# A change to a kernel

A Trainium2 kernel in raw Bass. Each change is traced through the code before it is run; then its result is given, and at the end why.

## The inputs

From the reference program:

~~~python
D_MODEL = 1024
BATCH = 1
SEQ = 512
DEPTH = 2
GRID_W = 64
CTX_LEN = 256
HEAD_DIM = 64
N_Q_HEADS = 8
N_KV_HEADS = 2
GQA_GROUP = N_Q_HEADS // N_KV_HEADS
ATTN_WIDTH = N_Q_HEADS * HEAD_DIM
KV_WIDTH = N_KV_HEADS * HEAD_DIM
CONV_GROUPS = 4
CONV_WIDTH = CONV_GROUPS * 64
CONV_K = 3
FOURIER_GROUPS = 4
FOURIER_GROUP_DIM = 64
FOURIER_WIDTH = FOURIER_GROUPS * FOURIER_GROUP_DIM
N_BRANCHES = 3
D_FF = 4 * D_MODEL
Q_BLOCK = 128
ROPE_THETA = 10000.0
ROPE_HALF = HEAD_DIM // 2
EPS = 1e-6
N_MOD = 6
OFF_B = 0
OFF_C = OFF_B + CONV_WIDTH
OFF_X = OFF_C + CONV_WIDTH
OFF_F = OFF_X + CONV_WIDTH
OFF_Q = OFF_F + FOURIER_WIDTH
OFF_K = OFF_Q + ATTN_WIDTH
OFF_V = OFF_K + KV_WIDTH
OFF_G = OFF_V + KV_WIDTH
IN_WIDTH = OFF_G + N_BRANCHES * D_MODEL
N_EVEN = (DEPTH + 1) // 2
N_ODD = DEPTH // 2
CONF_WIDTH = D_MODEL // 2
CONF_KERNEL = 31
LRU_WIDTH = D_MODEL // 2
LRU_HEADS = 8
LRU_HEAD_DIM = LRU_WIDTH // LRU_HEADS
LRU_CONV = 4
LRU_C = 8.0
AB_OUT = CONF_WIDTH + LRU_WIDTH
def setup_inputs(seed=0):
    out = dict(first_inputs(seed))
    for name, value in second_inputs(seed + 1).items():
        if name != "x":
            out[name + "_2"] = value
    return out
def setup_inputs(seed=0):
    import zlib
    import numpy as np
    out = dict(_drawn_inputs(seed))
    spreads = {}
    factors = {'ctx': 2.874,
     'g_q': 8.0,
     'g_k': 8.0,
     'conf_ln_b_2': 3.896,
     'lru_b_a_2': 22.341,
     'lru_b_x_2': 8.0}
    for name, (base, spread) in spreads.items():
        noise = np.random.default_rng([zlib.crc32(name.encode()), seed]).standard_normal(out[name].shape)
        drawn = base * np.exp(spread * noise) if base else spread * noise
        out[name] = __import__('jax').numpy.asarray(drawn.astype(out[name].dtype))
    for name, factor in factors.items():
        out[name] = (out[name] * factor).astype(out[name].dtype)
    return out
~~~

## The kernel

This version passes the check below. Parts that the changes do not touch are left out, as marked.

~~~python
import itertools
from contextlib import ExitStack
import numpy as np
import concourse.bass as bass
from concourse import mybir
F32 = mybir.dt.float32
F32R = mybir.dt.float32r
ALU = mybir.AluOpType
ACT = mybir.ActivationFunctionType
AX_X = mybir.AxisListType.X
P = 128
D = 1024
KB = D // P
SEQ = 512
CTX = 256
# ... lines 16 to 177 left out
    for kind, layer, stream, at in plan()[0]:
# ... lines 179 to 296 left out
        if self.i is not None and id(sem) in self.per:
# ... lines 298 to 312 left out
def build(nc, ws, vecs, mats, ropes, x_in, ctx_in, bv_in, out, upto=None):
# ... lines 314 to 317 left out
    with ExitStack() as stack:
# ... lines 319 to 326 left out
        xc = sb("xc", [P, KB, CTX])
        h_hi = sb("h_hi", [P, KB, SEQ], F32R)
        h_lo = sb("h_lo", [P, KB, SEQ], F32R)
        y_hi = sb("y_hi", [P, KB, SEQ], F32R)
        y_lo = sb("y_lo", [P, KB, SEQ], F32R)
        z = sb("z", [P, 16, SEQ])
        kv = sb("kv", [P, 12, SEQ], F32R)
        scr = sb("scr", [P, 4, SEQ])
        vec = sb("vec", [P, N_VCOL])
        mat = sb("mat", [P, 4 * P])
        mod = sb("mod", [P, DEPTH, N_MOD * KB, 2])
        gain = sb("gain", [P, DEPTH, 2, 2, KB])
        c_act = sb("c_act", [P, 16])
        c_wide = scr[:, 1, CTX:].rearrange("p (k c) -> p k c", k=KB)
        c_parts = sb("c_parts", [P, KB, 4], F32R)
        quad_pairs = sb("quad_pairs", [P, 8])
        mx = sb("mx", [P, 2, 4])
        p_sums = sb("p_sums", [P, 4, N_HEADS])
        small = sb("small", [P, 64])
        eps = sb("eps", [P, 1])
        decay = sb("decay", [P, 4])
        unused_root = sb("unused_root", [P, 1])
        unused_exp = sb("unused_exp", [P, 1])
        ones_r = sb("ones_r", [P, P], F32R)
        v_bias = sb("v_bias", [P, 8])
        o_bias = sb("o_bias", [P, 8])
        half_b = sb("half_b", [P, 8])
        half_ba = sb("half_ba", [P, 4])
        half_bx = sb("half_bx", [P, 4])
        half_decay = sb("half_decay", [P, 4])
        banks = stack.enter_context(nc.psum_tensor("bank4", [P, 4, SEQ], F32))
        bank = [banks[:, i, :] for i in range(4)]
        ring = stack.enter_context(nc.psum_tensor("ring", [P, R, SEQ], F32))
        ones, ident, head_ones, causal = (mat[:, i * P:(i + 1) * P] for i in range(4))
        kvf = kv[:, :, :].rearrange("p a b -> p (a b)")
        nk = SEQ + CTX
        k_pair = kvf[:, 0:2 * nk].rearrange("p (g k) -> p g k", g=2)
        v_pair = kvf[:, 4 * nk:6 * nk].rearrange("p (k g d) -> p k g d", k=KT_ALL, g=2)
        def prob_parts(stream, n):
            if stream == "ctx":
                both_ = y_hi[:, 4 + n % 2, :], y_lo[:, 4 + n % 2, :]
            elif n % 2:
                both_ = (two_flat(y, 4, 7) for y in (y_hi, y_lo))
            else:
                both_ = kvf[:, 2 * nk:4 * nk], kvf[:, 6 * nk:8 * nk]
            return tuple(y.rearrange("p (k q) -> p k q", q=CTX) for y in both_)
        def two_flat(buf, a, b):
            return buf[:, a:b, :].rearrange("p a b -> p (a b)")
        def probs(stream, n):
            if stream == "ctx":
                return z[:, 6 + 2 * (n % 2):8 + 2 * (n % 2), CTX:]
# ... lines 378 to 384 stand in the diff
            o = kv[:, 4 * b:4 * b + 4, :] if b < 3 else y_hi[:, 0:4, :]
            return o.bitcast(F32)
        gate_rows = slice(32, 40)
        row = (xv[gate_rows, 2, :], xv[gate_rows, 3, :])
        one_row = slice(0, 1)
        thr_row, den_row = xv[one_row, 2, :], xv[one_row, 3, :]
        def v_parts(y, h):
            return y[:, h // 4:8:2, h % 4 * P:(h % 4 + 1) * P]
        def row_of(h):
            return xv[:, h, :] if h < 2 else z[:, 8 + h, :] if h < 7 else z[:, 8, :]
        def head_out(h):
            return z[:, h // 2 + 4 * (h % 2), :]
        def v(name, i=0):
            return vec[:, VCOL[name][0] + i:VCOL[name][0] + i + 1]
        loaded = [sem(f"loaded{i}") for i in range(R)]
        s_mat = sem("matrices_loaded")
        s_in = sem("x_loaded")
        s_ctx = sem("ctx_loaded")
        s_rope = sem("rope_loaded")
        s_bv = sem("v_bias_loaded")
        w_hi_ready = sem("w_hi_ready")
        w_ready = sem("w_ready")
        tile_done = sem("tile_done")
        post = sem("post")
        evac = sem("evac")
        sq_ready = sem("sq_ready")
        ss_ready = sem("ss_ready")
        root_ready = sem("root_ready")
        t_ready = sem("t_ready")
        hi_ready = sem("hi_ready")
        lo_ready = sem("lo_ready")
        consts = sem("constants_ready")
        dve_own = sem("vector_own")
        act_own = sem("scalar_own")
        s_score = sem("scores_ready")
        s_max = sem("max_ready")
        s_turn = sem("probabilities_turned")
        s_p_hi = sem("probabilities_upper")
        s_sum = sem("value_halves_added")
        s_q = sem("q_ready")
        s_st = sem("scores_t_ready")
        s_exp = sem("exp_ready")
        s_p = sem("p_ready")
        s_pv = sem("pv_done")
        s_on = sem("o_read")
        s_recip = sem("reciprocals_ready")
        s_spread = sem("reciprocals_spread")
        s_vec = sem("vectors_loaded")
        s_silu = sem("conditions_activated")
        s_free = sem("scratch_free")
        s_qn = sem("q_normed")
# ... lines 436 to 442 left out
        s_gate_read = sem("fill_read_by_scalar")
# ... lines 444 to 519 left out
        s_out = sem("stored")
        block = stack.enter_context(nc.Block())
        def length(stream):
            return SEQ if stream == "main" else CTX
        def x_of(stream):
            return x if stream == "main" else xc
        def first_row(i):
            return ring[:, 2 * i, 0:2 * P]
        def first_rows(i):
            return scr[:, 3 - i, CTX:]
        def two_blocks(buf, b):
            return buf[:, b:b + 2, :].rearrange("p a b -> p (a b)")
        def first_tile(t):
            if t < R:
                return raw[:, t, :]
            if t in FIRST_AGAIN:
                return first_tile(FIRST_AGAIN[t])
            if t < 2 * R:
                return two_blocks(x, 2 * (t - R))
            return two_blocks(z, 2 * (t - 2 * R))
        def first_columns(i):
            return bank[2 + i][:, 0:2 * KB].rearrange("p (j q s) -> p q j s", j=2, s=2)
        bias_rows, bias_columns = scr[0:8, 1, 0:P], bank[2][:, 2 * KB:2 * KB + 8]
        xc_squares = z[:, 12:16, :].rearrange("p a b -> p (a b)")
        x_total = z[:, 0:2, CTX:]
        def x_square(k):
            return x_total if k == 0 else z[:, 2 + 2 * (k % 2):4 + 2 * (k % 2), CTX:]
        def summed(kind, layer, stream):
            return kind in ("roots", "norm2", "post_mix", "post_ffn") or (kind, layer) == ("pre_mix", 0)
        def first_roots(stream):
            return small[:, 56:60] if stream == "main" else small[:, 60:64]
        first_main = first_roots("main")
        CTX_BLOCKS = {**{56 + k: (k,) for k in range(6)}, 62: (6, 7)}
        CTX_LOWS = {**{57 + k: (k,) for k in range(5)}, 62: (5, 6), 63: (7,)}
        def ctx_normed(k):
            return z[:, k // 2 % 2, k % 2 * CTX:(k % 2 + 1) * CTX]
        def ctx_shift(k):
            return mod[:, 1, k:k + 1, 1:2].rearrange("p a b -> p (a b)")
        CTX_K, ctx_k_square = Z_B, z[:, Z_B + 1, :CTX]
        def summed_at(kind, layer, stream):
            return 0 if (kind, layer, stream) == ("roots", 0, "ctx") else 2
        root_cols, rstd_cols = small[:, 48:52], small[:, 52:56]
        def halves(ap):
            return ap.rearrange("p (g m) -> p g m", g=2)
        def by_parity(ap):
            return ap.rearrange("p (m g) -> p g m", g=2)
        def gate_out(i):
            m, branch = M_ORDER[i // 2], i % 2
            return scr[:, m % 2, :] if branch else z[:, m, :]
        def attn_gate(m):
            return z[:, 12 + m if m < 4 else 4 + m, :]
        class Fill:
# ... lines 572 to 577 stand in the diff
                    n[by] += 1
                    self.reader.append((by, n[by]))
                due = None
                for t, (kind, i) in enumerate(self.tiles):
                    if kind != "mod" or i % 2 == 0:
                        self.job.append(len(self.reader))
                        for _ in range(4 if kind == "branch" else 1):
                            job("dve" if kind == "branch" else "act")
                    else:
                        self.job.append(self.job[-1])
                    if due is not None and (kind == "gate" or t == len(self.tiles) - 1):
                        self.columns[t] = (due, len(self.reader))
                        job("dve")
                        due = None
                    if kind == "mod" and i % 8 == 7:
                        due = i // 8
                assert due is None
                self.n_act, self.n_dve = n["act"], n["dve"]
                cost = {"gate": 8 * 3 * self.T, "branch": 8 * 3 * self.T, "mod": 8 * 256}
                total = sum(cost[kind] for kind, _ in self.tiles)
                self.ends, at = [0], 0
                for t, (kind, _) in enumerate(self.tiles):
                    for k in range(8):
                        at += cost[kind] / 8
                        while len(self.ends) < shares and at >= total * len(self.ends) / shares:
                            self.ends.append(8 * t + k + 1)
                self.ends.append(8 * len(self.tiles))
                assert len(self.ends) == shares + 1
# ... lines 606 to 612 stand in the diff
                return self.four_rows(half // 4)[half % 4 * 32:half % 4 * 32 + 4, :]
        def tiles_of(stream):
            return 4 * N_HEADS if stream == "main" else N_HEADS
        def shares(stream):
            return 2 if stream == "main" else 3
        def fill_of(layer, stream, first):
            return Fill(layer, stream, first, shares(stream) * (tiles_of(stream) + 2))
        def branch_read(fl, pair_):
            t = fl.tiles.index(("branch", pair_))
            return fl.reader[fl.job[t] + 3][1]
        def rows_read(fl, half):
            t = fl.tiles.index(("mod", 2 * half))
            return fl.reader[fl.job[t]][1]
        def gate_read(fl, i):
            t = fl.tiles.index(("gate", i))
            return fl.reader[fl.job[t]][1]
        def fill_bank(h, i):
            job = 1 + 3 * h + (0 if h == 7 else i)
            return bank[2][:, :] if job % 2 else ring[:, 3, :]
        def turned_bank(h):
            return bank[2][:, :] if 3 * h % 2 else ring[:, 3, :]
        def head_root(n, w):
            return small[:, 8 * (n % 3):8 * (n % 3) + w]
        def head_rstd(n, w):
            return small[:, 24 + 8 * (n % 3):24 + 8 * (n % 3) + w]
        h_rstd = z[:, 10, :]
        def deferred(kind, layer):
            return 1 if kind == "ml_in" else 2 * layer
        scaled_before = (0, 2, 6)
        def projected(u):
            return scr[:, 0, :] if u == 0 else z[:, QK_ORDER[u - 1], :] if u < 9 else z[:, 15, :]
        def renormed(k):
            return z[:, (8, 9, 11)[k % 3], :]
        def first_raw(u):
            return z[:, 12 + u, :]
        def square_at(k, first, last=None):
            return scr[:, 2 if k == first else 3 if k == last else k % 2, :]
        def mod_weights(tile):
            b = 10 + 2 * (tile % MOD_BUFFERS)
            return z[:, b:b + 2, :].rearrange("p a b -> p (a b)")
        def mod_products(i, s):
            b = 2 + 2 * (2 * (i % 2) + s)
            return z[:, b:b + 2, :].rearrange("p a b -> p (a b)")
        def mod_sums(i, late=0):
            at0 = 16 * late
            return bank[2 + i % 2][:, at0:at0 + 2 * KB].rearrange("p (j s) -> p j s", s=2)
        def strip_sums(i, s):
            return bank[2 + i % 2][:, 2 * P * s:2 * P * (s + 1)]
        def strip_rows(i, s):
            return mod_products(i, s)[:, 0:2 * P]
        def turned_sums(i):
# ... lines 664 to 760 left out
        def _(act):
# ... lines 762 to 970 left out
            def query_key_parts(h, first=0, last=4):
# ... lines 972 to 974 left out
                parts = ((kv[s, b, :], q, 1.0), (kv[other, b, :], q, 1.0),
                         (kv[s, b + 2, :], k, HEAD ** -0.5), (kv[0:HEAD, b + 3, :], k, HEAD ** -0.5))
                for o, src, scale in parts[first:last]:
                    nc.scalar.activation(o, src, ACT.Copy, scale=scale).then_inc(s_qk_hi, 1)
            def exponentials(h, n):
# ... lines 980 to 982 left out
                nc.scalar.activation(e[:, j:j + P], e[:, j:j + P], ACT.Exp, bias=a_col).then_inc(s_exp, 1)
                if n < 3:
                    nc.scalar.activation(e[:, j + P:], row_of(h)[:, j + P:], ACT.Exp, bias=a_col)\
                        .then_inc(s_exp, 1)
# ... lines 987 to 994 left out
            def ml_in(first):
# ... lines 996 to 1013 left out
                def parts(k):
# ... lines 1015 to 1026 left out
                parts(0)
                parts(1)
# ... lines 1029 to 1031 left out
                parts(2)
                split(first + 6)
                biased(5)
                parts(3)
                parts(4)
                biased(6)
                parts(5)
                split(first + 7)
                biased(7)
                parts(6)
                parts(7)
# ... lines 1043 to 1235 left out
                head_roots(3, T, ss0, rot0)
                z_tile(c + 4, Z_B)
                head_roots(4, T, ss0, rot0)
                z_tile(c + 5, Z_C + 1)
                z_tile(c + 6, Z_X + 1)
                z_tile(c + 7, Z_B + 1)
                v_tile(stream, c + 8)
                C.next(ss_ready, 5)
                if stream == "main":
                    C.next(s_rot_read, 5)
            def attention(layer, stream, first):
                T, main = length(stream), stream == "main"
                fl, per, n_tiles_ = fill_of(layer, stream, first), shares(stream), tiles_of(stream)
                max0, hi0, turn0, pv0 = C.now(s_max), C.now(s_p_hi), C.now(s_turn), C.now(s_pv)
                read0 = C.now(s_fill_read)
                def fill(i):
                    for t, k in fl.share(i):
                        (kind, n), c = fl.tiles[t], first + t
                        if k == 0:
                            split(c)
                        if k < 7:
                            continue
                        if kind == "gate":
                            done(c)
                            if n % 2 and n >= 4:
                                act.wait_ge(s_fill_read, read0 + branch_read(fl, n // 4 - 1))
                            if n == 4:
                                act.wait_ge(s_free, C.next(s_free))
                            nc.scalar.activation(gate_out(n)[:, :T], fl.bank(fl.job[t])[:, :], ACT.Tanh,
                                                 scale=0.5)\
                                .then_inc(s_gate_read, 1)
                        elif kind == "mod" and n % 2:
                            done(c)
                            nc.scalar.activation(fl.rows(n // 2), fl.bank(fl.job[t])[0:4, 0:256],
                                                 ACT.Copy).then_inc(s_gate_read, 1)
                def upper_probs(n):
                    act.wait_ge(s_turn, turn0 + n + 1)
                    if main:
                        if n >= 4:
                            act.wait_ge(s_pv, pv0 + n // 2 - 1)
                        o = prob_parts(stream, n // 2)[0][:, :, n % 2 * P:(n % 2 + 1) * P]
                    else:
                        if n >= 2:
                            act.wait_ge(s_pv, pv0 + n - 1)
                        o = prob_parts(stream, n)[0]
                    nc.scalar.activation(o, turned(stream, n), ACT.Copy).then_inc(s_p_hi, 1)
                def exponentials(n):
                    act.wait_ge(s_max, max0 + n + 1)
                    if main:
                        h, qt = divmod(n, 4)
                        nc.scalar.activation(probs(stream, n), two_flat(ring, 0, 2)[:, 0:nk], ACT.Exp,
                                             bias=mx[:, h % 2, qt:qt + 1], accum_out=p_sums[:, qt, h:h + 1])\
# ... lines 1288 to 1294 stand in the diff
                def unnormed(h):
                    b, s = h // 2, slice(h % 2 * HEAD, (h % 2 + 1) * HEAD)
                    other = slice(HEAD - h % 2 * HEAD, P - h % 2 * HEAD)
                    act.wait_ge(s_pv, pv0 + (h + 1) * (2 if main else 1))
                    nc.scalar.activation(z[s, Z_Q + b, :T], bank[2 + h % 2][other, :T], ACT.Copy).then_inc(s_on, 1)
                for n in range(n_tiles_ + 2):
                    if n == 1:
                        v_upper(stream)
                    if 1 <= n <= n_tiles_:
                        upper_probs(n - 1)
                    if n < n_tiles_:
                        exponentials(n)
                    for i in range(per):
                        fill(per * n + i)
                        if not main and i == 0 and n < KB:
                            if n == 0:
                                act.wait_ge(s_in, 16)
                            if n >= 3:
                                act.wait_ge(s_x_added, n - 1)
                            nc.scalar.activation(x_square(n), x[:, n, :].rearrange("p (a t) -> p a t", a=2), ACT.Square)\
                                .then_inc(s_x_sq, 1)
                    if main:
                        if n % 4 == 1 and n >= 5:
                            unnormed(n // 4 - 1)
                    elif n >= 2:
                        unnormed(n - 2)
                C.next(s_max, n_tiles_)
                C.next(s_p_hi, n_tiles_)
                C.next(s_turn, n_tiles_)
                C.next(s_on, N_HEADS)
                C.next(s_pv, N_HEADS * (2 if main else 1))
                C.next(s_fill_read, fl.n_dve)
            def merge(layer, stream, first):
                T = length(stream)
                def gate(m):
                    c = first + m
                    split(c)
                    done(c)
                    nc.scalar.activation(attn_gate(m)[:, :T], ring[:, c % R, :T], ACT.Tanh, scale=0.5).then_inc(evac, 1)
                gate(0)
                gate(1)
                upper(4, lambda k: z[:, Z_Q + k, :T], lambda k: y_hi[:, 4 + k, :T])
                gate(2)
                gate(3)
                act.wait_ge(s_free, C.next(s_free))
                for m in range(4, KB):
                    gate(m)
                for j in range(4):
                    split(first + KB + j)
                    for m in (2 * j, 2 * j + 1):
                        act.wait_ge(t_ready, C.next(t_ready))
                        nc.scalar.activation(h_hi[:, m, :T], z[:, m, :T], ACT.Copy, scale=0.5).then_inc(hi_ready, 1)
# ... lines 1347 to 1435 left out
        def _(pe):
# ... lines 1437 to 1614 left out
                        m = three(bank[tt][:, fb * 256:(fb + 1) * 256], y_hi[:, 2 + fb, s], y_lo[:, 2 + fb, s],
                                  *w(first + 4, 0, 256), True, True)
                m.then_inc(tile_done, 1)
                z_tile(first + 5)
                pe.wait_ge(lo_ready, C.next(lo_ready, T // P))
                half, nkt = T // 2, T // 2 // P
                per = TILE // half
                for parity in range(2):
                    at0 = parity * 2 * nkt
                    c = first + 6 + at0 // per
                    if at0 % per == 0:
                        ready(c)
                    for fb in range(2):
                        for idx in range(2 * nkt):
                            cs, kt = divmod(idx, nkt)
                            a = slice(fb * 256 + cs * P, fb * 256 + (cs + 1) * P)
                            b = 4 + parity * nkt + kt
                            m = three(bank[fb][:, parity * half:(parity + 1) * half], y_hi[:, b, a], y_lo[:, b, a],
                                      *w(c, at0 % per + idx, half), idx == 0, idx == 2 * nkt - 1)
                    if parity or nf > 1:
                        m.then_inc(tile_done, 1)
                c = first + 6 + nf
                z_tile(c)
                pe.wait_ge(lo_ready, C.next(lo_ready, 2))
                head_sums(0, T)
                z_tile(c + 1)
                head_spread(0, T, qn0)
                head_sums(1, T)
                z_tile(c + 2)
                head_spread(1, T, qn0)
                head_sums(2, T)
                z_tile(c + 3)
                head_spread(2, T, qn0)
                head_sums(3, T)
                z_tile(c + 4)
                head_spread(3, T, qn0)
                head_sums(4, T)
                z_tile(c + 5)
                head_spread(4, T, qn0)
                z_tile(c + 6)
                z_tile(c + 7)
                C.next(s_qn, 5)
                pe.wait_ge(s_qn, C.now(s_qn))
                ready(c + 8)
                product(c + 8, T, h_hi, h_lo, o=bank[2][:, :T])
            def attention(layer, stream, first):
                T, main = length(stream), stream == "main"
                fl, per, n_tiles_ = fill_of(layer, stream, first), shares(stream), tiles_of(stream)
                pe.wait_ge(post, first + R - 1)
                kts = list(range(0 if main else SEQ // P, KT_ALL))
                c0, n_k = kts[0] * P, len(kts) * P
                exp0, p0, on0, sum0 = C.now(s_exp), C.now(s_p), C.now(s_on), C.now(s_sum)
# ... lines 1667 to 1674 stand in the diff
                            pe.wait_ge(s_fill_read, dve0 + n)
                def fill(i):
                    for t, k in fl.share(i):
                        (kind, n), c, job = fl.tiles[t], first + t, fl.job[t]
                        if k == 0:
                            pe.wait_ge(w_ready, c + 1)
                        if kind == "gate":
                            if k == 0:
                                bank_free(job)
                            m = three(fl.bank(job), *w(c, k), h_hi[:, k, :T], h_lo[:, k, :T], k == 0, k == 7)
                        elif kind == "branch":
                            if (n, k) == (0, 0):
                                pe.wait_ge(lo_ready, y_four + 2)
                            if k % 2 == 0:
                                bank_free(job + k // 2)
                            b = (0, 1, 2, 3)[k % 4]
                            m = three(fl.bank(job + k // 2), *w(c, k), y_hi[:, b, :T], y_lo[:, b, :T],
                                      k % 2 == 0, k % 2 == 1)
                            if k in (1, 3, 5):
                                m.then_inc(s_part, 1)
                        else:
                            if (n % 2, k) == (0, 0):
                                bank_free(job)
                            weights = (w_hi, w_lo)[k % 2][:, c % R, k // 2 * 256:(k // 2 + 1) * 256]
                            m = nc.tensor.matmul(fl.bank(job)[0:4, 0:256], c_parts[:, n % 2 * 4 + k // 2, :], weights,
                                                 start=(n % 2, k) == (0, 0), stop=(n % 2, k) == (1, 7))
                        if k == 7:
                            m.then_inc(tile_done, 1)
                            if t in fl.columns:
                                columns(*fl.columns[t])
                def columns(four, job):
                    bank_free(job)
                    pe.wait_ge(s_gate_read, act0 + rows_read(fl, 4 * four + 3))
                    for j in range(2):
                        m = nc.tensor.matmul(fl.bank(job)[:, 8 * j:8 * j + 8], fl.four_rows(four)[:, j * P:(j + 1) * P],
                                             quad_pairs[:, :], start=True, stop=True)
                    m.then_inc(s_mod_cols, 1)
                def scores(n):
                    h = n // 4 if main else n
# ... lines 1714 to 1727 stand in the diff
                                             start=False, stop=True)
# ... lines 1729 to 1736 stand in the diff
                            m = nc.tensor.transpose(o[:, i, :], src[:, i * P:(i + 1) * P], ident)
                        else:
                            for qt in range(2):
                                m = nc.tensor.transpose(o[:, i, qt * P:(qt + 1) * P],
                                                        src[:, qt, i * P:(i + 1) * P], ident)
                    m.then_inc(s_turn, 1)
                def values(n):
                    h, j = divmod(n, 2) if main else (n, 0)
                    g = h // 4
                    pe.wait_ge(s_p, p0 + (2 * n + 2 if main else n + 1))
                    if h >= 2 and j == 0:
                        pe.wait_ge(s_on, on0 + h - 1)
                        pe.wait_ge(s_sum, sum0 + h - 1)
                    q = slice(j * CTX, (j + 1) * CTX)
                    p_hi, p_lo = prob_parts(stream, n)
                    o, last = bank[2 + h % 2], len(kts) - 1
                    def with_lower(i):
                        nc.tensor.matmul(o[0:HEAD, q], v_pair[:, kts[i], g, 0:HEAD], p_lo[:, i, :], start=False, stop=False)
                    for i, kt in enumerate(kts):
                        if i:
                            with_lower(i)
                        m = nc.tensor.matmul(o[:, q], v_pair[:, kt, g, :], p_hi[:, i, :], start=i == 0, stop=i == last)
                        if i == 0:
                            with_lower(i)
                    m.then_inc(s_pv, 1)
                for n in range(n_tiles_ + 2):
                    if 1 <= n <= n_tiles_:
                        turn_probs(n - 1)
                    if n < n_tiles_:
                        scores(n)
                    fill(per * n)
                    if n == 0:
                        v_turned(stream, first + R)
                    if main:
                        if n >= 3 and n % 2:
                            values((n - 3) // 2)
                    elif n >= 2:
                        values(n - 2)
                    for i in range(1, per):
                        fill(per * n + i)
                C.next(s_exp, n_tiles_)
                C.next(s_p, n_tiles_)
                C.next(s_on, N_HEADS)
                C.next(s_sum, N_HEADS)
                C.next(lo_ready, 3)
                C.next(s_gate_read, fl.n_act)
                C.next(s_fill_read, fl.n_dve)
                C.next(s_mod_cols, len(fl.columns))
            def reciprocals_spread(b, T):
                if b == 0:
                    pe.wait_ge(s_recip, C.next(s_recip))
                if b == 2:
                    pe.wait_ge(s_on, C.now(s_on))
                    pe.wait_ge(s_sum, C.now(s_sum))
                for qt in range(T // P):
                    m = nc.tensor.transpose(bank[b][:, qt * P:(qt + 1) * P],
                                            scr[:, qt, b * P:(b + 1) * P], ident)
# ... lines 1794 to 2030 left out
            def mlstm(first):
# ... lines 2032 to 2070 left out
                def values(h, n):
                    k = C.next(s_p)
                    pe.wait_ge(s_prod_hi, k - p0)
                    pe.wait_ge(s_p, k)
# ... lines 2075 to 2080 left out
                    b = 8 + 2 * ((k - p0 - 1) % 2)
# ... lines 2082 to 2098 left out
                st0, p0 = C.now(s_st), C.now(s_p)
# ... lines 2100 to 2137 left out
                C.next(s_exp, 7 * N_HEADS)
# ... lines 2139 to 2202 left out
        def _(dve):
# ... lines 2204 to 2383 left out
                T, nf, main = length(stream), mix_tiles(stream), stream == "main"
# ... lines 2385 to 2444 left out
                step(nc.vector.scalar_tensor_tensor(o[:, 1:T], u[:, 0:T - 1], wv(0), o[:, 1:T], ALU.mult, ALU.add))
                step(nc.vector.scalar_tensor_tensor(o[:, 0:T - 1], u[:, 1:T], wv(2), o[:, 0:T - 1], ALU.mult, ALU.add))
                step(nc.vector.tensor_tensor(o, o, z[:, Z_B + b, :T], ALU.mult))
                both(o, y_hi[:, b, :T], y_lo[:, b, :T])
            def queries(stream, n):
                h, j = divmod(n, 2) if stream == "main" else (n, n % 2)
                src = slice(j * CTX, (j + 1) * CTX) if stream == "main" else slice(0, CTX)
                o = slice(j * CTX, (j + 1) * CTX)
                b, s = h // 2, slice(h % 2 * HEAD, (h % 2 + 1) * HEAD)
                other = slice(HEAD - h % 2 * HEAD, P - h % 2 * HEAD)
                step(nc.vector.tensor_scalar(y_hi[s, 7, o], z[s, Z_Q + b, src], HEAD ** -0.5, None, ALU.mult))
                nc.vector.tensor_copy(y_hi[other, 7, o], f(y_hi[s, 7, o])).then_inc(s_q, 1)
                nc.vector.scalar_tensor_tensor(y_lo[0:HEAD, 7, o], z[s, Z_Q + b, src], HEAD ** -0.5, f(y_hi[s, 7, o]),
                                               ALU.mult, ALU.subtract).then_inc(s_q, 1)
                C.next(s_q, 2)
            def attention(layer, stream, first):
                T, main = length(stream), stream == "main"
                fl, per, n_tiles_ = fill_of(layer, stream, first), shares(stream), tiles_of(stream)
                gate0, on0 = C.now(s_gate_read), C.now(s_on)
                def fill(i):
                    for t, k in fl.share(i):
                        (kind, n), c, job = fl.tiles[t], first + t, fl.job[t]
                        if k == 0 and kind != "branch":
                            lower_w(c)
                        if kind == "branch" and k % 2:
                            m, branch = M_ORDER[2 * n + k // 4], k // 2 % 2
                            if k < 7:
                                dve.wait_ge(s_part, C.next(s_part))
                            else:
                                done(c)
                            dve.wait_ge(s_gate_read, gate0 + gate_read(fl, 4 * n + k // 2))
                            o, ps = gate_out(4 * n + k // 2)[:, :T], fl.bank(job + k // 2)
                            step(nc.vector.scalar_tensor_tensor(o, o, 1.0, ps, ALU.add, ALU.mult),
                                 dve_own if branch else s_fill_read)
                            if branch:
                                step(nc.vector.tensor_tensor(z[:, m, :T], z[:, m, :T], o, ALU.add), s_fill_read)
                            if k == 7:
                                lower_w(c)
                        if k == 7 and t in fl.columns:
                            columns(*fl.columns[t])
                def columns(four, job):
                    dve.wait_ge(s_mod_cols, C.next(s_mod_cols))
                    b0 = VCOL[f"b_mod{fl.of}"][0] + 8 * four
                    step(nc.vector.tensor_tensor(mod[:, fl.of, 8 * four:8 * four + 8, :].rearrange("p (q j) s -> p q j s", j=2),
                                                 fl.bank(job)[:, 0:16].rearrange("p (j q s) -> p q j s", j=2, q=4),
                                                 vec[:, b0:b0 + 8].rearrange("p (q j o) -> p q j o", j=2, o=1)
                                                 .to_broadcast([P, 4, 2, 2]), ALU.add), s_fill_read)
                    if four in (1, 4):
                        gains(fl.of, four // 3)
                def maxima(n):
                    dve.wait_ge(s_score, C.next(s_score))
                    if main:
# ... lines 2497 to 2503 stand in the diff
                    dve.wait_ge(s_p_hi, C.next(s_p_hi))
                    hi, lo = prob_parts(stream, n // 2 if main else n)
                    q = slice(n % 2 * P, (n % 2 + 1) * P) if main else slice(0, CTX)
                    nc.vector.tensor_tensor(lo[:, :, q], turned(stream, n), f(hi[:, :, q]), ALU.subtract).then_inc(s_p, 1)
                def halves_added(h):
                    b, s = h // 2, slice(h % 2 * HEAD, (h % 2 + 1) * HEAD)
                    dve.wait_ge(s_on, on0 + h + 1)
                    o = z[s, Z_Q + b, :T]
                    step(nc.vector.tensor_tensor(o, o, bank[2 + h % 2][s, :T], ALU.add), s_sum)
                for n in range(n_tiles_ + 2):
                    if n < n_tiles_:
                        maxima(n)
                    if n == 1:
                        v_lower(stream)
                    if 1 <= n <= n_tiles_:
                        lower_probs(n - 1)
                    if n == n_tiles_:
                        dve.sem_inc(post, len(fl.tiles) - R + 1)
                    fill(per * n)
                    if main:
                        if n % 2 == 0 and n // 2 + 1 < 2 * N_HEADS and n >= 2:
                            queries(stream, n // 2 + 1)
                        if n % 4 == 2 and n >= 6:
                            halves_added(n // 4 - 1)
                        fill(per * n + 1)
                        continue
                    if n + 2 < N_HEADS:
                        queries(stream, n + 2)
                    fill(per * n + 1)
                    if n >= 3:
                        halves_added(n - 3)
                    if 1 <= n <= KB:
                        x_add(n - 1)
                    fill(per * n + 2)
                dve.sem_inc(post, R - 1)
                C.next(post, len(fl.tiles))
                step(nc.vector.reciprocal(p_sums[:, 0:T // P, :], p_sums[:, 0:T // P, :]))
                for qt in range(T // P):
                    m = nc.vector.tensor_copy(scr[:, qt, :].rearrange("p (h d) -> p h d", h=N_HEADS), p_sums[:, qt, :].rearrange("p (h o) -> p h o", o=1)
                                              .to_broadcast([P, N_HEADS, HEAD]))
                m.then_inc(s_recip, 1)
                halves_added(N_HEADS - 1)
                C.next(s_exp, n_tiles_)
                C.next(s_p, n_tiles_)
                C.next(s_on, N_HEADS)
                C.next(s_pv, N_HEADS * (2 if main else 1))
                C.next(s_gate_read, fl.n_act)
            def merge(stream, first):
                T = length(stream)
                def normed(b):
                    dve.wait_ge(s_spread, C.next(s_spread))
# ... lines 2555 to 3038 left out
            def mlstm(first):
                prod0 = C.now(s_prod)
                def weights(h, n):
                    dve.wait_ge(s_exp, C.next(s_exp, 2 if n < 3 else 1))
                    dve.wait_ge(s_st, C.next(s_st))
                    k = 4 * h + n
                    if k >= 2:
                        dve.wait_ge(s_p, p0 + k - 1)
# ... lines 3047 to 3049 left out
                def lower_part(h, n):
# ... lines 3051 to 3053 left out
                    issue(nc.vector.tensor_tensor(kv[:, b + 1, j], scr[:, 2 + k % 2, j], f(kv[:, b, j]), ALU.subtract), s_p)
# ... lines 3055 to 3091 left out
                p0, gate0 = C.now(s_p), C.now(s_gate_read)
# ... lines 3093 to 3229 left out
~~~

## The check

Each version is built for the chip and then run in the instruction-level simulator with its race detector on. The run must end, and the outputs must be finite and agree with the reference within bounds. A version can fail by a data race, a semaphore race, a deadlock, NaN or inf, wrong values, a read of memory that it has not written, or a refusal by the build. The simulator fills memory that was never written with NaN and refuses most reads of bytes that still belong to an earlier tile.

## Change 1, to the kernel above

~~~diff
--- before.py
+++ after.py
@@ -378,7 +378,7 @@
             return two_flat(z, 14 - 2 * (n % 2), 16 - 2 * (n % 2))[:, 0:nk]
         def turned(stream, n):
             if stream == "ctx":
-                return bank[n % 2][:, :].rearrange("p (k q) -> p k q", q=CTX)
+                return bank[0].rearrange("p (k q) -> p k q", q=CTX)
             return banks[:, 0:2, :].rearrange("p a b -> p (a b)")[:, 0:nk].rearrange("p (k q) -> p k q", q=P)
         xv = xc[:, :, :].rearrange("p a b -> p (a b)").rearrange("p (a b) -> p a b", b=SEQ)
         def conv_columns(b):
@@ -572,6 +572,7 @@
             def __init__(self, layer, stream, first, shares):
                 self.first, self.T, self.layer, self.of = first, length(stream), layer, HALF_GROUPS[layer, stream][0]
                 self.tiles = fill_tiles(layer, stream)
+                self.places = 2 if stream == "main" else 4
                 self.job, self.reader, self.columns = [], [], {}
                 n = {"act": 0, "dve": 0}
                 def job(by):
@@ -606,7 +607,8 @@
             def share(self, i):
                 return [divmod(s, 8) for s in range(self.ends[i], self.ends[i + 1])]
             def bank(self, job):
-                return ring[:, 2 + job % 2, :self.T]
+                o = (ring[:, 2, :], ring[:, 3, :], ring[:, 1, :], bank[1])[job % self.places]
+                return o[:, :self.T]
             def four_rows(self, four):
                 return z[:, 15, four % 2 * 256:(four % 2 + 1) * 256]
             def rows(self, half):
@@ -1288,7 +1290,7 @@
                             .then_inc(s_exp, 1)
                         return
                     for qt in range(2):
-                        m = nc.scalar.activation(probs(stream, n)[:, qt, :], ring[:, n % 2, qt * CTX:(qt + 1) * CTX],
+                        m = nc.scalar.activation(probs(stream, n)[:, qt, :], ring[:, 0, qt * CTX:(qt + 1) * CTX],
                                                  ACT.Exp, bias=mx[:, n % 2, qt:qt + 1],
                                                  accum_out=p_sums[:, qt, n:n + 1])
                     m.then_inc(s_exp, 1)
@@ -1667,8 +1669,8 @@
                 act0, dve0 = C.now(s_gate_read), C.now(s_fill_read)
                 y_four = C.now(lo_ready)
                 def bank_free(job):
-                    if job >= 2:
-                        by, n = fl.reader[job - 2]
+                    if job >= fl.places:
+                        by, n = fl.reader[job - fl.places]
                         if by == "act":
                             pe.wait_ge(s_gate_read, act0 + n)
                         else:
@@ -1714,14 +1716,14 @@
                     g = h // 4
                     if not main or n % 2 == 0:
                         pe.wait_ge(s_q, C.next(s_q, 2))
-                    if n >= (1 if main else 2):
-                        pe.wait_ge(s_exp, exp0 + n - (0 if main else 1))
+                    if n:
+                        pe.wait_ge(s_exp, exp0 + n)
                     if main:
                         q0 = n % 4 * P
                         parts = [(ring[:, a // SEQ, 0:min(SEQ, n_k - a)], q0, a, min(a + SEQ, n_k))
                                  for a in range(0, n_k, SEQ)]
                     else:
-                        parts = [(ring[:, n % 2, qt * CTX:(qt + 1) * CTX], n % 2 * CTX + qt * P, 0, CTX) for qt in range(2)]
+                        parts = [(ring[:, 0, qt * CTX:(qt + 1) * CTX], n % 2 * CTX + qt * P, 0, CTX) for qt in range(2)]
                     for o, q0, a, e in parts:
                         nc.tensor.matmul(o, y_hi[:, 7, q0:q0 + P], k_pair[:, g, c0 + a:c0 + e], start=True, stop=False)
                         m = nc.tensor.matmul(o, y_lo[:, 7, q0:q0 + P], k_pair[:, g, c0 + a:c0 + e],
@@ -1729,8 +1731,8 @@
                     m.then_inc(s_score, 1)
                 def turn_probs(n):
                     pe.wait_ge(s_exp, exp0 + n + 1)
-                    if n >= (1 if main else 2):
-                        pe.wait_ge(s_p, p0 + n - (0 if main else 1))
+                    if n:
+                        pe.wait_ge(s_p, p0 + n)
                     src, o = probs(stream, n), turned(stream, n)
                     for i in range(len(kts)):
                         if main:
@@ -2497,7 +2499,7 @@
                         h, qt = divmod(n, 4)
                         m = nc.vector.reduce_max(mx[:, h % 2, qt:qt + 1], two_flat(ring, 0, 2)[:, 0:nk], AX_X, negate=True)
                     else:
-                        m = nc.vector.reduce_max(mx[:, n % 2, 0:2], ring[:, n % 2, :].rearrange("p (q k) -> p q k", q=2),
+                        m = nc.vector.reduce_max(mx[:, n % 2, 0:2], ring[:, 0, :].rearrange("p (q k) -> p q k", q=2),
                                                  AX_X, negate=True)
                     m.then_inc(s_max, 1)
                 def lower_probs(n):
~~~

### Trace

1. The diff in order.
- `turned`: the ctx result moves from `bank[n % 2]` to `bank[0]`.
- `Fill.__init__`: new `self.places`, 2 for main and 4 for ctx.
- `Fill.bank`: jobs rotate over `ring[:, 2]`, `ring[:, 3]`, `ring[:, 1]`, `bank[1]`, modulo `places`.
- ACT `exponentials`: ctx reads `ring[:, 0]`.
- PE `bank_free`: look-back of `places` instead of 2.
- PE `scores`: ctx writes `ring[:, 0]`; the wait becomes `exp0 + n` for n ≥ 1.
- PE `turn_probs`: the wait becomes `p0 + n` for n ≥ 1.
- DVE `maxima`: ctx reads `ring[:, 0]`.

2. Names and shapes. Inside method `bank`, the name `bank[1]` is looked up in the enclosing `build`, not the class body, so it is the list `bank = [banks[:, i, :] ...]`. All four places are `[P, SEQ]` views, and `o[:, :self.T]` gives `[P, 256]` for ctx. The mod use `[0:4, 0:256]` and the column use `[:, 0:16]` fit. `bank[0].rearrange("p (k q) -> p k q", q=CTX)` gives `[P, 2, 256]`. `places` is set before any use. For main, `job % 2` selects ring 2 or 3 as before, and its two waits reduce to the old expressions. Only ctx changes.

3. Are the score places consistent in ctx? The writer is `ring[:, 0, qt * CTX:...]`, the maximum reads `ring[:, 0, :]`, and the exponential reads `ring[:, 0, qt * CTX:...]`. `mx` keeps `n % 2` in both writer and reader. The query columns `n % 2 * CTX + qt * P` are unchanged.

4. Can scores(n) overwrite scores(n-1) too early?
- n = 0: no wait inside this group.
- n = 1: `pe.wait_ge(s_exp, exp0 + 1)`. That increment is on exponential 0's second half. ACT is strict FIFO, and the first half precedes it.
- n = 7: exp0 + 7, exponential 6 finished.

The exponential itself waits `max0 + n + 1`, so the maximum has read the bank too. Both readers are closed by one wait. It is also no new delay: `turn_probs(n - 1)` just before waits for `exp0 + n`.

5. Turned probabilities in the single bank 0. turn_probs(0) has no s_p wait; turn_probs(1) waits p0 + 1; turn_probs(7) waits p0 + 7. `s_p` rises on `lower_probs`, which reads `turned(stream, n)` after `s_p_hi`, the ACT reader's increment. So both readers of turn n-1 precede turn n.

6. Does the tighter s_p wait close a cycle? Take PE trip n = 4: turn_probs(3) needs s_p = p0 + 3, meaning lower_probs(2), in DVE trip 3. That follows maxima(3), fed by PE scores(3) in trip 3, and `s_p_hi` from upper_probs(2) in ACT trip 3, fed by PE turn_probs(2) in trip 3. DVE trip 2 ahead of it needs fills of PE trip 2 or earlier and queries after maxima(2). ACT's square at trip 3 needs `s_x_added` = 2, given by x_add(1) in DVE trip 2. Nothing needs PE trip 4. The last trip, n = 8: turn_probs(7) needs lower_probs(6), DVE trip 7. No cycle appears. The longer fill look-back only removes PE waits.

7. Fill rotation. Jobs 0 to 3 take ring 2, ring 3, ring 1, bank 1; job 4 takes ring 2 and waits on `fl.reader[0]`; job 7 takes bank 1 and waits on `fl.reader[3]`. `reader` holds one entry per job, appended by `job`, with running act and dve counts. A branch tile has four dve jobs and four `s_fill_read` increments: branch 0 increments on its PSUM read, branch 1 on the add after it. A mod pair shares one job and one ACT read; a columns job has one DVE read. Counts match: `self.job` and `columns` use the same indices on all engines.

8. Do ring 1 and bank 1 have other users in the ctx loop? Scores now use ring 0, turns bank 0, values `bank[2 + h % 2]`, fills ring 1 to 3 and bank 1. Eight banks, disjoint. `v_turned` writes a bank that is not printed. Main's turn_probs(0) writes banks 0 and 1 at trip 1 waiting only for `exp0 + 1`, while `v_lower` comes in DVE trip 1 after maxima(1). A v_turned result in bank 1 for main would be overwritten before that read, which makes bank 1 unlikely, though a ctx-only choice stays unseen.

9. First use of ring 1 and bank 1, which takes no `bank_free` wait for jobs 2 and 3. Ring: `pe.wait_ge(post, first + R - 1)` opens attention; it already has to free rings 2 and 3 for jobs 0 and 1. The tile before attention, v, goes to `bank[2][:, :T]`. Bank 1: the mixing work ends with `pe.wait_ge(s_qn, C.now(s_qn))` after five head results, so head spreads are read; the Fourier results in `bank[fb]` are followed by `lo_ready` waits. The bodies of `head_sums` and `head_spread` are left out.

10. Does faster PE break buffers beyond PSUM? ACT's `gate_out` into scr keeps its own wait on `branch_read`. `fl.rows` has two halves of z block 15; ACT writes after `done(c)`, and PE's matmuls complete in program order, so columns of two groups earlier are already read. DVE's first three parts of a branch tile are counted by `s_part`, the fourth by `tile_done`. Weight slots are guarded by `tile_done` counts, independent of PSUM places.

11. After the loop: could merge overwrite ring 1 or bank 1 under a late fill reader? `dve.sem_inc(post, len(fl.tiles) - R + 1)` comes at n = n_tiles_, before the last DVE fills, and apparently admits one merge tile early. Which slot that tile has depends on left-out constants. Its weights also have to be lowered: fills show PE waiting on `w_ready`, supplied by DVE's `lower_w` in queue order. The DVE fills wait on ACT's gate and row reads through `s_gate_read` or `s_mod_cols`. Bank 1 is next seen in reciprocals_spread(1), after `s_recip`, which DVE raises after its last fill. The remaining doubt sits in unseen merge lines.

12. Accumulation bits. The Trainium skill's PSUM page says a first matmul clears the written-bits of its whole 2 KiB bank in the quadrants written. Each fill job owns its bank until read. Scores open the second half of ring 0 after the first half's group is closed, as complete pairs, so no open group loses bits.

13. Weighing. No printed line yields a race, a cycle or a wrong place. The riskiest access is job 3's write of `bank[1]` with no `bank_free` wait; the printed closure is the `s_qn` wait before attention, with ctx turns confined to `bank[0]`. The forecast is a pass, with some doubt for the unseen `v_turned` and merge lines.

Verdict before the run: it passes the check (chance of passing: 86 in 100).

### Result

The version passed the check. It also gave the right result on a Trainium2 chip.

## Why change 1 passed

A near version failed with a data race:

~~~text
PsumBankConflict: PSUM bank conflict (core 0): PE WRITE(ring) and the earlier Activation READ(ring) both use PSUM bank 6, partitions 0-31, and nothing orders them: the earlier instruction is Activation instruction #79 and engine PE is only synchronized with Activation instructions through #78.
Prior Instruction I-757 : ACT Activation wait:S[tile_done]>=37 out=[dt.float32@z_set+3072:[[8192, 128], [1, 256]]] in=[dt.float32@ring_set+1024:[[2048, 128], [1, 256]], 0, 0.5, 0] func=ActivationFunctionType.Tanh  update:S[fill_read_by_scalar]++1
[cut]
~~~

From that version to this one (the hunks that bear on the fault; 6 others are left out):

~~~diff
--- before.py
+++ after.py
@@ -573,5 +573,5 @@
                 self.first, self.T, self.layer, self.of = first, length(stream), layer, HALF_GROUPS[layer, stream][0]
                 self.tiles = fill_tiles(layer, stream)
-                self.places = 2 * SEQ // self.T
+                self.places = 2 if stream == "main" else 4
                 self.job, self.reader, self.columns = [], [], {}
                 n = {"act": 0, "dve": 0}
@@ -608,6 +608,6 @@
                 return [divmod(s, 8) for s in range(self.ends[i], self.ends[i + 1])]
             def bank(self, job):
-                o = job // 2 % (self.places // 2) * self.T
-                return ring[:, 2 + job % 2, o:o + self.T]
+                o = (ring[:, 2, :], ring[:, 3, :], ring[:, 1, :], bank[1])[job % self.places]
+                return o[:, :self.T]
             def four_rows(self, four):
                 return z[:, 15, four % 2 * 256:(four % 2 + 1) * 256]
~~~

The change holds because each ctx fill job gets a whole PSUM bank of its own: `o = (ring[:, 2, :], ring[:, 3, :], ring[:, 1, :], bank[1])[job % self.places]`. The four-job look-back, `by, n = fl.reader[job - fl.places]`, therefore names the last job in that same bank. Ring 1 and `bank[1]` become available because scores now stay in `ring[:, 0, ...]` and turned probabilities in `bank[0]`, with waits tightened to `exp0 + n` and `p0 + n`.

The near version had the same look-back, but its places were half banks: `o = job // 2 % (self.places // 2) * self.T` inside `ring[:, 2 + job % 2, o:o + self.T]`. For ctx, `places` was 4, so job j and job j - 2 shared a bank at different columns, and job j waited only for job j - 4.

The message shows this: a Tanh with `scale` 0.5 reads 256 columns at `ring_set+1024`, the start of ring 2, while a PE write uses the same bank, synchronized with ACT only through #78 and not #79. The write is likely the fill matmul two jobs later, in the other half. The rule is the PSUM page's: two engines collide by bank and quadrant, even at disjoint columns. The simulator reports it too.

The trace in hindsight. The forecast was right. Step 7 decided it: four places, and a look-back of four to the same place; step 12's "Each fill job owns its bank until read" states the whole-bank ownership that the near version lacked. Steps 4 and 5 close the single score and turn banks.

Step 8's "Eight banks, disjoint" is right: ring 0, `bank[0]`, the two of `bank[2 + h % 2]` and the four fill places make 1 + 1 + 2 + 4 = 8. Step 6 is wrong only in calling n = 8 the last trip: the loop is `range(n_tiles_ + 2)`, which for ctx ends at n = 9, and n = 8 is the last trip that calls `turn_probs`. Its argument is not affected.

Steps 8, 9 and 11 rest on left-out lines (`v_turned`, the head helpers, the merge on PE and DVE). The pass settles those doubts for the simulator; the chip run gave the right result.

To carry over. When PSUM places are multiplied and the reuse wait looks further back, check that no two places share a bank and quadrant: with two places in one bank and quadrant, the wait must cover the last reader of that bank and quadrant, not only of the same columns.
